# Start-up order, larger staging rings in the mixing stage, and engine balance of the first FFN pair

A Trainium2 kernel in Tile, reviewed for correctness before it was run.

## The reference

~~~python
import math, functools
import jax, jax.numpy as jnp
from jax import lax
import numpy as np
D_MODEL = 1024
BATCH = 1
SEQ = 512
DEPTH = 2
HEAD_DIM = 64
N_HEADS = 8
N_KV_GROUPS = 2
Q_W = N_HEADS * HEAD_DIM
KV_W = N_KV_GROUPS * HEAD_DIM
NSA_GATE_W = N_HEADS * 3
L_CMP = 32
CMP_STRIDE = 16
L_SEL = 64
N_TOPK = 16
W_WIN = 512
Q_BLK = 64
PHI_HIDDEN = 256
SGU_GROUPS = 8
SGU_HEAD = 64
SGU_W = SGU_GROUPS * SGU_HEAD
CHUNK = 128
D_FF = 2816
ROPE_THETA = 10000.0
EPS = 1e-6
NEG_INF = -1e30
FORCE = 1e9
IN_WIDTHS = (Q_W, KV_W, KV_W, KV_W, KV_W, KV_W, KV_W, NSA_GATE_W, 2 * SGU_W, D_MODEL, D_MODEL)
IN_SPLITS = tuple(int(s) for s in np.cumsum(IN_WIDTHS)[:-1])
IN_TOTAL = int(sum(IN_WIDTHS))
kernel_name = "hybrid_nsa_gmlp_macaron_trunk"
def rmsnorm(x, g):
    xf = x.astype(jnp.float32)
    y = xf * lax.rsqrt(jnp.mean(xf * xf, axis=-1, keepdims=True) + EPS)
    return (y * g.astype(jnp.float32)).astype(x.dtype)
def swiglu(h, w_gate_up, w_down):
    g, u = jnp.split(h @ w_gate_up, 2, axis=-1)
    return (jax.nn.silu(g) * u) @ w_down
def rope(x, pos):
    dh = x.shape[-1]
    inv = ROPE_THETA ** (-jnp.arange(0, dh, 2, dtype=jnp.float32) / dh)
    ang = pos.astype(jnp.float32)[:, None] * inv[None, :]
    cos = jnp.concatenate([jnp.cos(ang)] * 2, axis=-1)[:, None, :].astype(x.dtype)
    sin = jnp.concatenate([jnp.sin(ang)] * 2, axis=-1)[:, None, :].astype(x.dtype)
    x1, x2 = jnp.split(x, 2, axis=-1)
    return x * cos + jnp.concatenate([-x2, x1], axis=-1) * sin
def masked_softmax(s, mask):
    s = jnp.where(mask, s.astype(jnp.float32), NEG_INF)
    return jax.nn.softmax(s, axis=-1)
def nsa_attention(q, k_cmp, v_cmp, k_sel, v_sel, k_win, v_win, gates,
                  pos_k, pos_v, phik1, phik2, phiv1, phiv2):
    B, S, H, Dh = q.shape
    G = N_KV_GROUPS
    HPG = H // G
    scale = Dh ** -0.5
    n_cmp = (S - L_CMP) // CMP_STRIDE + 1
    n_sel = S // L_SEL
    n_topk = min(N_TOPK, n_sel)
    tok_idx = jnp.arange(n_cmp)[:, None] * CMP_STRIDE + jnp.arange(L_CMP)[None, :]
    def compress(kv, pe, w1, w2):
        blk = kv[:, tok_idx] + pe[None, None, :, None, :]
        flat = blk.transpose(0, 1, 3, 2, 4).reshape(B, n_cmp, G, L_CMP * Dh)
        return jax.nn.gelu(flat @ w1) @ w2
    cmp_start = jnp.arange(n_cmp) * CMP_STRIDE
    cmp_end = cmp_start + (L_CMP - 1)
    kc = rope(compress(k_cmp, pos_k, phik1, phik2), cmp_end)
    vc = compress(v_cmp, pos_v, phiv1, phiv2)
    sel_start = jnp.arange(n_sel) * L_SEL
    ov = jnp.minimum(cmp_start[:, None] + L_CMP, sel_start[None, :] + L_SEL) - \
        jnp.maximum(cmp_start[:, None], sel_start[None, :])
    sel_map = (jnp.clip(ov, 0) / L_CMP).astype(jnp.float32)
    ksb = k_sel.reshape(B, n_sel, L_SEL, G, Dh).transpose(0, 3, 1, 2, 4)
    vsb = v_sel.reshape(B, n_sel, L_SEL, G, Dh).transpose(0, 3, 1, 2, 4)
    kwp = jnp.pad(k_win, ((0, 0), (W_WIN, 0), (0, 0), (0, 0)))
    vwp = jnp.pad(v_win, ((0, 0), (W_WIN, 0), (0, 0), (0, 0)))
    bi = jnp.arange(B)[:, None, None, None]
    gi = jnp.arange(G)[None, :, None, None]
    blk_ids = jnp.arange(n_sel)
    def q_block(qb):
        q0 = qb * Q_BLK
        t = q0 + jnp.arange(Q_BLK)
        qh = lax.dynamic_slice_in_dim(q, q0, Q_BLK, axis=1).reshape(B, Q_BLK, G, HPG, Dh)
        gb = lax.dynamic_slice_in_dim(gates, q0, Q_BLK, axis=1).reshape(B, Q_BLK, G, HPG, 3)
        s = jnp.einsum('bqghd,bngd->bghqn', qh, kc) * scale
        valid = cmp_end[None, :] <= t[:, None]
        p_cmp = masked_softmax(s, valid) * jnp.any(valid, axis=-1)[:, None]
        o_cmp = jnp.einsum('bghqn,bngd->bqghd', p_cmp.astype(vc.dtype), vc)
        imp = jnp.einsum('bghqn,nj->bgqj', p_cmp, sel_map)
        cur = t // L_SEL
        imp = jnp.where(blk_ids[None, :] == cur[:, None], FORCE,
                        jnp.where(blk_ids[None, :] > cur[:, None], -FORCE, imp))
        _, idx = lax.top_k(imp, n_topk)
        ks = ksb[bi, gi, idx]
        vs = vsb[bi, gi, idx]
        kpos = idx[..., None] * L_SEL + jnp.arange(L_SEL)
        smask = (kpos <= t[:, None, None]).reshape(B, G, 1, Q_BLK, n_topk * L_SEL)
        s = jnp.einsum('bqghd,bgqkld->bghqkl', qh, ks) * scale
        p = masked_softmax(s.reshape(B, G, HPG, Q_BLK, n_topk * L_SEL), smask)
        o_sel = jnp.einsum('bghqx,bgqxd->bqghd', p.astype(vs.dtype),
                           vs.reshape(B, G, Q_BLK, n_topk * L_SEL, Dh))
        kw = lax.dynamic_slice_in_dim(kwp, q0, W_WIN + Q_BLK, axis=1)
        vw = lax.dynamic_slice_in_dim(vwp, q0, W_WIN + Q_BLK, axis=1)
        wpos = q0 - W_WIN + jnp.arange(W_WIN + Q_BLK)
        d = t[:, None] - wpos[None, :]
        wmask = (d >= 0) & (d < W_WIN) & (wpos[None, :] >= 0)
        s = jnp.einsum('bqghd,bkgd->bghqk', qh, kw) * scale
        p = masked_softmax(s, wmask)
        o_win = jnp.einsum('bghqk,bkgd->bqghd', p.astype(vw.dtype), vw)
        o = gb[..., 0:1] * o_cmp + gb[..., 1:2] * o_sel + gb[..., 2:3] * o_win
        return o.reshape(B, Q_BLK, H * Dh)
    out = lax.map(q_block, jnp.arange(S // Q_BLK))
    return out.transpose(1, 0, 2, 3).reshape(B, S, H * Dh)
def spatial_gating(uv, norm_g, w_s, b_s):
    u, v = jnp.split(jax.nn.gelu(uv), 2, axis=-1)
    v = rmsnorm(v, norm_g)
    B, S, _ = v.shape
    v = v.reshape(B, S // CHUNK, CHUNK, SGU_GROUPS, SGU_HEAD)
    ws = w_s * jnp.tril(jnp.ones((CHUNK, CHUNK), w_s.dtype))
    v = jnp.einsum('gts,bcsgd->bctgd', ws, v) + b_s.T[None, None, :, :, None]
    return u * v.reshape(B, S, SGU_W)
def setup_inputs(seed: int = 0) -> dict:
    key = jax.random.key(seed)
    ks = jax.random.split(key, 24)
    f32 = jnp.float32
    def nrm(k, shape, scale):
        return jax.random.normal(k, shape, f32) * scale
    def gain(k, shape):
        return 1.0 + 0.01 * jax.random.normal(k, shape, f32)
    L = DEPTH
    return {
        "x": jax.random.normal(ks[0], (BATCH, SEQ, D_MODEL), f32),
        "ffn1_norm": gain(ks[1], (L, D_MODEL)),
        "ffn1_w_gate_up": nrm(ks[2], (L, D_MODEL, 2 * D_FF), D_MODEL ** -0.5),
        "ffn1_w_down": nrm(ks[3], (L, D_FF, D_MODEL), D_FF ** -0.5),
        "mix_norm": gain(ks[4], (L, D_MODEL)),
        "w_in": nrm(ks[5], (L, D_MODEL, IN_TOTAL), D_MODEL ** -0.5),
        "cmp_pos_k": nrm(ks[6], (L, L_CMP, HEAD_DIM), 0.1),
        "cmp_pos_v": nrm(ks[7], (L, L_CMP, HEAD_DIM), 0.1),
        "phi_k_w1": nrm(ks[8], (L, L_CMP * HEAD_DIM, PHI_HIDDEN), (L_CMP * HEAD_DIM) ** -0.5),
        "phi_k_w2": nrm(ks[9], (L, PHI_HIDDEN, HEAD_DIM), PHI_HIDDEN ** -0.5),
        "phi_v_w1": nrm(ks[10], (L, L_CMP * HEAD_DIM, PHI_HIDDEN), (L_CMP * HEAD_DIM) ** -0.5),
        "phi_v_w2": nrm(ks[11], (L, PHI_HIDDEN, HEAD_DIM), PHI_HIDDEN ** -0.5),
        "sgu_norm": gain(ks[12], (L, SGU_W)),
        "sgu_w_s": nrm(ks[13], (L, SGU_GROUPS, CHUNK, CHUNK), CHUNK ** -0.5),
        "sgu_b_s": gain(ks[14], (L, SGU_GROUPS, CHUNK)),
        "proj_a": nrm(ks[15], (L, Q_W, D_MODEL), Q_W ** -0.5),
        "proj_b": nrm(ks[16], (L, SGU_W, D_MODEL), SGU_W ** -0.5),
        "w_out": nrm(ks[17], (L, D_MODEL, D_MODEL), D_MODEL ** -0.5),
        "ffn2_norm": gain(ks[18], (L, D_MODEL)),
        "ffn2_w_gate_up": nrm(ks[19], (L, D_MODEL, 2 * D_FF), D_MODEL ** -0.5),
        "ffn2_w_down": nrm(ks[20], (L, D_FF, D_MODEL), D_FF ** -0.5),
        "final_norm": gain(ks[21], (D_MODEL,)),
    }
def reference(x, ffn1_norm, ffn1_w_gate_up, ffn1_w_down, mix_norm, w_in,
              cmp_pos_k, cmp_pos_v, phi_k_w1, phi_k_w2, phi_v_w1, phi_v_w2,
              sgu_norm, sgu_w_s, sgu_b_s, proj_a, proj_b, w_out,
              ffn2_norm, ffn2_w_gate_up, ffn2_w_down, final_norm):
    B, S, _ = x.shape
    pos = jnp.arange(S)
    for l in range(DEPTH):
        x = x + 0.5 * swiglu(rmsnorm(x, ffn1_norm[l]), ffn1_w_gate_up[l], ffn1_w_down[l])
        h = rmsnorm(x, mix_norm[l])
        (q, kc, vc, ksel, vsel, kwin, vwin, g_nsa, uv, g_a, g_b) = \
            jnp.split(h @ w_in[l], IN_SPLITS, axis=-1)
        q = rope(q.reshape(B, S, N_HEADS, HEAD_DIM), pos)
        kv = lambda t: t.reshape(B, S, N_KV_GROUPS, HEAD_DIM)
        y_a = nsa_attention(
            q, kv(kc), kv(vc), rope(kv(ksel), pos), kv(vsel), rope(kv(kwin), pos), kv(vwin),
            jax.nn.sigmoid(g_nsa).reshape(B, S, N_HEADS, 3),
            cmp_pos_k[l], cmp_pos_v[l], phi_k_w1[l], phi_k_w2[l], phi_v_w1[l], phi_v_w2[l])
        y_b = spatial_gating(uv, sgu_norm[l], sgu_w_s[l], sgu_b_s[l])
        merged = jax.nn.sigmoid(g_a) * (y_a @ proj_a[l]) + jax.nn.sigmoid(g_b) * (y_b @ proj_b[l])
        x = x + merged @ w_out[l]
        x = x + 0.5 * swiglu(rmsnorm(x, ffn2_norm[l]), ffn2_w_gate_up[l], ffn2_w_down[l])
    return rmsnorm(x, final_norm)
_first_inputs = setup_inputs
def setup_inputs(seed=0):
    import zlib
    import numpy as np
    out = dict(_first_inputs(seed))
    spreads = {}
    factors = {'ffn1_norm': 8.0,
     'mix_norm': 7.945,
     'cmp_pos_k': 8.0,
     'cmp_pos_v': 2.991,
     'sgu_norm': 8.0,
     'sgu_b_s': 8.0,
     'ffn2_norm': 8.0,
     'final_norm': 5.477}
    for name, (base, spread) in spreads.items():
        noise = np.random.default_rng([zlib.crc32(name.encode()), seed]).standard_normal(out[name].shape)
        drawn = base * np.exp(spread * noise) if base else spread * noise
        out[name] = __import__('jax').numpy.asarray(drawn.astype(out[name].dtype))
    for name, factor in factors.items():
        out[name] = (out[name] * factor).astype(out[name].dtype)
    return out
_narrow_inputs = setup_inputs
def setup_inputs(seed=0):
    out = dict(_narrow_inputs(seed))
    wider = {'cmp_pos_v': 12.0,
     'sgu_norm': 6.95,
     'sgu_b_s': 4.69,
     'ffn2_norm': 5.51,
     'final_norm': 6.15}
    for name, times in wider.items():
        mean = out[name].mean()
        out[name] = (mean + times * (out[name] - mean)).astype(out[name].dtype)
    return out
_drawn_inputs = setup_inputs
def setup_inputs(seed=0):
    import zlib
    import numpy as np
    out = dict(_drawn_inputs(seed))
    spreads = {}
    factors = {}
    for name, (base, spread) in spreads.items():
        noise = np.random.default_rng([zlib.crc32(name.encode()), seed]).standard_normal(out[name].shape)
        drawn = base * np.exp(spread * noise) if base else spread * noise
        out[name] = __import__('jax').numpy.asarray(drawn.astype(out[name].dtype))
    for name, factor in factors.items():
        out[name] = (out[name] * factor).astype(out[name].dtype)
    return out
~~~

## The kernel before

This version passed the check below.

Parts that the change does not touch are left out, as marked.

~~~python
import math
from contextlib import ExitStack
import numpy as _np
import concourse.bass as bass
import concourse.tile as tile
from concourse import mybir
from concourse._compat import with_exitstack
F32 = mybir.dt.float32
F32R = mybir.dt.float32r
AF = mybir.ActivationFunctionType
ALU = mybir.AluOpType
AX = mybir.AxisListType
PSUM = bass.MemoryType.PSUM
P = 128
S = 512
KD = 8
NT = 4
DEPTH = 2
NG = (3 * DEPTH + 1) * KD
CHUNKS = ((0, 6), (6, 12), (12, 18), (18, 22))
LAG = 1
AHEAD = 100
WARM = 10
FIRST, LATER = 4, 3
def SEVEN(j, begins):
    return j % 3 < 2 and (FIRST if begins else LATER) <= j < 21
NEG = -1e30
EPS = 1e-6
C_ID, C_MASK, C_CM, C_VAL, C_COSC, C_SINC, C_TRI, C_END = 0, 128, 640, 696, 697, 729, 761, 889
T_KC, T_VC, T_KSEL, T_KWIN, T_Q, T_GB, T_GA = 0, 1, 2, 3, 4, 8, 16
SBUF_COST = {"DVE": (154, 1.05), "ACT": (205, 0.835), "POOL": (150, 3.2)}
TABLES = {AF.Silu: 1, AF.Gelu_apprx_tanh: 2, AF.Exp: 3, AF.Tanh: 3, AF.Sqrt: 4}
class View:
    def __init__(self, buf, steps, ids, parts, dtype, gen):
        self.buf, self.steps, self.ids, self.parts, self.dtype, self.gen = buf, steps, ids, parts, dtype, gen
# ... lines 36 to 42 left out
    def __getitem__(self, key):
        key = key if isinstance(key, tuple) else (key,)
        first, rest = key[0], key[1:]
        a, b, _ = first.indices(self.parts[1] - self.parts[0])
        parts = (self.parts[0] + a, self.parts[0] + b)
        return self._with(lambda ap: ap[key], self.ids[rest] if rest else self.ids, parts)
    def rearrange(self, text, **sizes):
        left, right = (side.split() for side in text.replace("(", " ( ").replace(")", " ) ").split("->"))
        assert left[0] == "p" and right[0] == "p"
        def groups(words):
            out, cur = [], None
            for w in words[1:]:
                if w == "(":
                    cur = []
                elif w == ")":
                    out.append(cur)
                    cur = None
                elif cur is not None:
                    cur.append(w)
                else:
                    out.append([w])
            return out
        lg, rg = groups(left), groups(right)
# ... lines 66 to 106 left out
class Recorder:
    def __init__(self, nc):
        self.nc, self.ops, self.rings, self.bias, self.ahead, self.serial = nc, [], {}, {}, 0, 0
        self.real = {"PE": nc.tensor, "DVE": nc.vector, "ACT": nc.scalar, "POOL": nc.gpsimd, "SP": nc.sync}
    def ring(self, tag, n, cols, dtype=F32, psum=False):
        self.rings[tag] = [[(Buffer(f"{tag}_{k}", cols, dtype, psum), 0) for k in range(n)], 0, cols, dtype]
    def over(self, tag, places, cols, dtype=F32):
        self.rings[tag] = [places, 0, cols, dtype]
    def tile(self, tag, shape):
# ... lines 116 to 175 left out
    def order(self):
# ... lines 177 to 188 left out
        while len(out) < len(ops):
# ... lines 190 to 210 left out
            for u in users[i]:
                same = ops[u][0] == e
                ready[u] = max(ready[u], t + (busy if same and e != "SP" else lat + 70))
                left[u] -= 1
                if not left[u]:
                    cand[ops[u][0]].append(u)
        self.span = max(free.values())
        return out
    def issue(self, sbuf, psum):
        for places, *_ in self.rings.values():
            for b, _ in places:
                if b.log and b.ap is None:
                    b.ap = (psum if b.psum else sbuf).tile([P, b.cols], b.dtype, tag=b.name, name=b.name)
        for i in self.order():
            engine, op, args, kw, *_ = self.ops[i]
            args = [v.real() if isinstance(v, View) else v for v in args]
            kw = {k: v.real() if isinstance(v, View) else v for k, v in kw.items()}
            getattr(self.real[engine], op)(*args, **kw)
@with_exitstack
def trunk(ctx: ExitStack, tc, d):
    rec = Recorder(tc.nc)
    act, vec, pool, pe, sync = (Engine(rec, e) for e in ("ACT", "DVE", "POOL", "PE", "SP"))
    act = act.activation
    for tag, n, cols in (("cst", 1, C_END), ("gains", 1, NG), ("pes", 1, 32), ("sgub", 1, DEPTH * 8),
                         ("ones", 1, P), ("x", 1, KD * S), ("rbc", 1, S), ("eps", 1, 1),
                         ("GN", 1, NT * 24), ("t", 4, S), ("tb", 2, S), ("pc", 1, 256), ("rcol", 2, 4), ("rhalf", 1, 4), ("ss", 1, 4), ("rv", 1, 4), ("sm4", 8, 4), ("sm8", 4, 8)):
        rec.ring(tag, n, cols)
    for tag, n, cols in (("VH", 1, NT * S), ("VL", 1, NT * S), ("kc", 1, P), ("vc", 1, 2 * P)):
        rec.ring(tag, n, cols, F32R)
    W = [Buffer(f"W{k}", 2048, F32, False) for k in range(5)]
    WH = [Buffer(f"WH{k}", 1024, F32R, False) for k in range(3)]
    WL = [Buffer(f"WL{k}", 1024, F32R, False) for k in range(3)]
    RB = [Buffer(f"RB{k}", 1024, F32R, False) for k in range(12)]
    V = [rec.rings[t][0][0][0] for t in ("VH", "VL")]
    G = Buffer("G", S, F32, False)
    YB = Buffer("YB", 2048, F32, False)
    rec.over("YA", [(YB, 0)], 2048)
    def units(*bufs):
        return [(b, c) for b in bufs for c in range(0, b.cols, 1024)]
    def halves(*bufs):
        return [(b, c) for b in bufs for c in range(0, b.cols, 512)]
    for tag, places, cols, dtype in (
            ("Xraw", [(W[0], 0), (W[1], 0)], 2048, F32), ("Fraw", units(W[0], W[1]), 1024, F32),
            ("S", [(W[2], 0)], 2048, F32), ("T32", [(W[3], 0)], 1024, F32), ("Txa", [(W[4], 0)], S, F32), ("Txb", [(W[4], 512)], S, F32), ("ss0", [(W[4], 1536)], S, F32),
            ("Fhi", units(*WH), 1024, F32R), ("Flo", units(*WL), 1024, F32R),
            ("F22h", halves(V[1])[:2], S, F32R), ("F22l", halves(V[1])[2:], S, F32R),
            ("raw", units(W[0], W[1])[:3], 1024, F32), ("whi", units(*WH), 1024, F32R), ("wlo", units(*WL)[:2], 1024, F32R),
            ("U", [(W[2], 0)], 2048, F32), ("pA", halves(W[3]), S, F32), ("pB", halves(W[4]), S, F32),
            ("ga", halves(W[1])[2:] + [(G, 0)], S, F32), ("diagh", [(WL[2], 0)], S, F32R), ("diagl", [(WL[2], 512)], S, F32R)):
        rec.over(tag, places, cols, dtype)
    for k in range(24):
        rec.over(f"R{k}", [(RB[k // 2], k % 2 * 512)], S, F32R)
    for k, place in enumerate([(b, 0) for b in RB[6:]] + units(V[0])):
        rec.over(("Th", "Tl")[k // 4] + str(k % 4), [place], 1024, F32R)
    rec.over("TT", units(YB), 1024)
    for k in range(KD):
        rec.ring(f"xh{k}", 1, S, F32R)
        rec.ring(f"xl{k}", 1, S, F32R)
    for k in range(8):
        rec.ring(f"b{k}", 1, S, F32, True)
    cst, gains, sgub, ones, rbc, eps = (
        rec.tile(t, [P, rec.rings[t][2]]) for t in ("cst", "gains", "sgub", "ones", "rbc", "eps"))
    x = rec.tile("x", [P, KD, S])
    pool.memset(ones, 1.0)
    pool.memset(eps, EPS)
    ident = cst[:, C_ID:C_ID + P]
    def bank(n, name):
        return rec.tile(f"b{n}", [P, S])
    def rt(n, name):
        return rec.tile(f"R{n}", [P, S])
    def tt(name):
        return rec.tile("t", [P, S])
    def small(cols, name):
        return rec.tile(f"sm{cols}", [P, cols])
    def f(ap):
        return ap.bitcast(F32)
    def split(hi, lo, src):
        act(hi, src, AF.Copy)
        vec.tensor_tensor(lo, src, f(hi), op=ALU.subtract)
    first = []
    def stage(src, n, mask=None):
        return load(src, n, mask)
    def load(src, n, mask=None):
        raw, hi, lo = (rec.tile(t, [P, 1024]) for t in st["rings"])
        rec.ahead = AHEAD
        sync.dma_start(raw[:, :n], src)
        if mask is not None:
            mask(raw)
        split(hi[:, :n], lo[:, :n], raw[:, :n])
        rec.ahead = 0
        return hi, lo
    def mm3(ps, lh, ll, rh, rl, start, stop):
        pe.matmul(ps, lhsT=lh, rhs=rh, start=start, stop=False)
        pe.matmul(ps, lhsT=lh, rhs=rl, start=False, stop=False)
        pe.matmul(ps, lhsT=ll, rhs=rh, start=False, stop=stop)
    def cols(n, first=0):
        return [slice(k * P, (k + 1) * P) for k in range(first, first + n)]
    def chain(ps, ops):
        n = len(ops)
        for k in range(n + LAG):
            if k < n:
                lh, _, rh, rl = ops[k]
                pe.matmul(ps, lhsT=lh, rhs=rh, start=k == 0, stop=False)
                pe.matmul(ps, lhsT=lh, rhs=rl, start=False, stop=False)
            if k >= LAG:
                _, ll, rh, _ = ops[k - LAG]
                pe.matmul(ps, lhsT=ll, rhs=rh, start=False, stop=k == n + LAG - 1)
    st = {"rings": ("Fraw", "Fhi", "Flo")}
    def norm_begin(gidx):
        st["g"] = gains[:, gidx * KD:(gidx + 1) * KD]
        st["xh"], st["xl"] = [None] * KD, [None] * KD
        st["Th"], st["Tl"] = [None] * 4, [None] * 4
        st["s"] = None
    def norm_square(k):
        if st["s"] is None:
            st["s"] = rec.tile("ss0", [P, S])
            act(st["s"], x[:, k, :], AF.Square)
        else:
            sq = tt("sq")
            act(sq, x[:, k, :], AF.Square)
            eng = pool if k < 6 else vec
            eng.tensor_tensor(st["s"], st["s"], sq, op=ALU.add)
    def norm_operand(k):
        g = st["g"][:, k:k + 1]
        xh = rec.tile(f"xh{k}", [P, S])
        xl = rec.tile(f"xl{k}", [P, S])
        st["xh"][k], st["xl"][k] = xh, xl
        act(xh, x[:, k, :], AF.Copy, scale=g)
        vec.scalar_tensor_tensor(xl, x[:, k, :], g, f(xh), op0=ALU.mult, op1=ALU.subtract)
    def norm_sums(q):
        t, xa, xb = rec.tile("T32", [P, 1024]), rec.tile("Txa", [P, S]), rec.tile("Txb", [P, S])
        act(xa, x[:, q, :], AF.Copy, scale=st["g"][:, q:q + 1])
        act(xb, x[:, q + 4, :], AF.Copy, scale=st["g"][:, q + 4:q + 5])
        n1, n2, t3, t4 = (t[:, n * 256:(n + 1) * 256] for n in range(4))
        vec.tensor_tensor(n1, xa[:, 0:256], xa[:, 256:512], op=ALU.subtract)
        vec.scalar_tensor_tensor(n2, xb[:, 256:512], -1.0, n1, op0=ALU.mult, op1=ALU.subtract)
        vec.tensor_tensor(t3, xb[:, 256:512], xa[:, 256:512], op=ALU.subtract)
        vec.scalar_tensor_tensor(t4, n2, -1.0, xb[:, 0:256], op0=ALU.mult, op1=ALU.subtract)
        st["Th"][q], st["Tl"][q] = rec.tile(f"Th{q}", [P, 1024]), rec.tile(f"Tl{q}", [P, 1024])
        split(st["Th"][q], st["Tl"][q], t)
    def norm_prep(k):
        norm_square(k)
        norm_operand(k)
    def rsqrt(out, src, scale):
        w = src.shape[1]
        hv, r0, t = small(4, "hv")[:, :w], small(4, "r0")[:, :w], small(4, "t")[:, :w]
        act(t, src, AF.Sqrt, scale=scale, bias=eps)
        vec.tensor_scalar(hv, src, -0.5 * scale, -0.5 * EPS, op0=ALU.mult, op1=ALU.add)
        vec.reciprocal(r0, t)
        vec.tensor_tensor(t, r0, r0, op=ALU.mult)
        vec.tensor_tensor(t, t, hv, op=ALU.mult)
        vec.scalar_tensor_tensor(out, t, 1.5, r0, op0=ALU.add, op1=ALU.mult)
    def norm_rows(ps, t0, n, more=None):
        for i in range(n):
            ti = slice((t0 + i) * P, (t0 + i + 1) * P)
            pe.matmul(ps[:, i:i + 1], lhsT=st["s"][:, ti], rhs=ones[:, 0:1], start=True, stop=more is None)
            if more is not None:
                pe.matmul(ps[:, i:i + 1], lhsT=more[:, ti], rhs=ones[:, 0:1], start=False, stop=True)
        rcol = rec.tile("rcol", [P, 4])
        rsqrt(rcol[:, 0:n], ps[:, 0:n], 1.0 / 1024.0)
        dg = tt("dg")
        vec.tensor_tensor(dg[:, 0:n * P].rearrange("p (i q) -> p i q", i=n),
                          ident.unsqueeze(1).to_broadcast([P, n, P]),
                          rcol[:, 0:n].unsqueeze(2).to_broadcast([P, n, P]), op=ALU.mult)
        pe.matmul(ps[:, 0:n * P], lhsT=ones, rhs=dg[:, 0:n * P], start=True, stop=True)
        return rcol
    def norm_finish(b):
        ps = bank(b, "ps_r")
        rcol = norm_rows(ps, 0, NT)
        vec.tensor_copy(rbc, ps)
        return rcol
    def pair_load(src):
        X = rec.tile("Xraw", [P, 2048])
        rec.ahead = AHEAD
        for k in range(2):
            sync.dma_start(X[:, k * 1024:(k + 1) * 1024], src[:, k * 1024:(k + 1) * 1024])
        rec.ahead = 0
        return X
    def pair_split(X, seven):
        names, rec.ahead = {}, AHEAD
        def part(src, keys):
            w = 512 * len(keys)
            hi, lo = (rec.tile(t, [P, w]) for t in (("Fhi", "Flo") if w > 512 else ("F22h", "F22l")))
            split(hi, lo, src)
            for n, key in enumerate(keys):
                names[key] = hi[:, n * 512:(n + 1) * 512], lo[:, n * 512:(n + 1) * 512]
        if not seven:
            part(X[:, 0:1024], ("22", "21"))
            part(X[:, 1024:2048], ("11", "12"))
# ... lines 400 to 402 left out
        Sm = rec.tile("S", [P, 2048])
        s4 = Sm.rearrange("p (a c) -> p a c", a=4)
        x4 = X.rearrange("p (a c) -> p a c", a=4)
        vec.tensor_tensor(s4[:, 0:4:3, :], x4[:, 0:3:2, :], x4[:, 1:2, :].to_broadcast([P, 2, 512]), op=ALU.add)
        vec.tensor_tensor(Sm[:, 512:1024], Sm[:, 0:512], X[:, 1024:1536], op=ALU.add)
        part(Sm[:, 0:1024], ("s1", "s2"))
        vec.tensor_tensor(Sm[:, 1024:1536], Sm[:, 512:1024], X[:, 1536:2048], op=ALU.add)
        part(Sm[:, 1024:2048], ("s4", "s3"))
        part(X[:, 0:512], ("22",))
        rec.ahead = 0
        return names
    nb = [0]
    def next_bank():
        nb[0] += 1
        return bank(nb[0] % 6, "ps_gu")
    def pair_plain(w):
        out = []
        for p, q in (("21", "22"), ("11", "12")):
            ps = next_bank()
            ops = []
            for k in range(KD):
                h, lo = w[p if k < 4 else q]
                c = slice(k % 4 * P, (k % 4 + 1) * P)
                ops.append((h[:, c], lo[:, c], st["xh"][k], st["xl"][k]))
            chain(ps, ops)
            out.append(ps)
        g, u = tt("g"), tt("u")
        vec.tensor_tensor(g, out[0], rbc, op=ALU.mult)
        act(g, g, AF.Silu)
        vec.tensor_tensor(u, out[1], rbc, op=ALU.mult)
        pool.tensor_tensor(u, u, g, op=ALU.mult)
        return u
    def pair_seven(w):
        xh, xl, Th, Tl = st["xh"], st["xl"], st["Th"], st["Tl"]
        def times(o, key, kind):
            h, lo = w[key]
            ops = []
            for k in range(4):
                cc = slice(k * P, (k + 1) * P)
                yh, yl, n = {"11": (xh[k], xl[k], 0), "21": (xh[k + 4], xl[k + 4], 0),
                             "22": (xh[k + 4], xl[k + 4], 1), "n1": (Th[k], Tl[k], 0), "n2": (Th[k], Tl[k], 1),
                             "t3": (Th[k], Tl[k], 2), "t4": (Th[k], Tl[k], 3)}[kind]
                t = slice(n * 256, (n + 1) * 256)
                ops.append((h[:, cc], lo[:, cc], yh[:, t], yl[:, t]))
            chain(o, ops)
        def two(v):
            return v.unsqueeze(1).to_broadcast([P, 2, 256])
        def half(v):
            return v.rearrange("p (a c) -> p a c", a=2)
        A, B, C, D = (next_bank() for _ in range(4))
        s1, TT = tt("s1")[:, 0:256], rec.tile("TT", [P, 1024])
        L, R = TT[:, 0:512], TT[:, 512:1024]
        times(A[:, 0:256], "11", "11")
        act(s1, A[:, 0:256], AF.Copy)
        times(B[:, 0:256], "12", "21")
        times(B[:, 256:512], "s2", "n2")
# ... lines 459 to 466 left out
        for v, r in ((L, rbc[:, 0:256]), (R, rbc[:, 256:512])):
            pool.tensor_tensor(half(v), half(v), two(r), op=ALU.mult)
        u = tt("u")
        t4 = TT.rearrange("p (a b c) -> p a b c", a=2, b=2)
        act(t4[:, :, 1, :], t4[:, :, 1, :], AF.Silu, scale=-1.0)
        pool.tensor_tensor(half(u), t4[:, :, 0, :], t4[:, :, 1, :], op=ALU.mult)
        return u
    def ffn(gu, dn, l, gnext):
        st["rings"] = ("Fraw", "Fhi", "Flo")
        norm_finish(7)
        for c0, c1 in CHUNKS:
            hh, hl = [], []
            for j in range(c0, c1):
                seven = SEVEN(j, gnext == 1)
                w = first.pop() if first else pair_split(pair_load(gu[l, j]), seven)
                u = (pair_seven if seven else pair_plain)(w)
                if j == 0:
                    for q in range(4):
                        norm_sums(q)
                h = rt(2 * (j % 6), "hh")
                lo = rt(2 * (j % 6) + 1, "hl")
                split(h, lo, u)
                hh.append(h)
                hl.append(lo)
            last = c1 == 22
            final = last and gnext == 3 * DEPTH
            nk, fin = c1 - c0, []
            if last:
                norm_begin(gnext)
            for dd in range(KD):
                wh, wl = stage(dn[l, dd, :, c0 * P:c1 * P], nk * P)
                if final and dd == KD - 1:
                    act(small(4, "warm")[:, 0:1], st["s"][:, 0:1], AF.Sqrt)
                ps = bank(6 + dd % 2, "ps_dn")
                for lo, hi in ((0, 256), (256, S)) if final and dd == KD - 1 else ((0, S),):
                    ts = slice(lo, hi)
                    if lo:
                        ps = bank(5, "ps_dn")
                    chain(ps[:, ts], [(wh[:, c], wl[:, c], hh[k][:, ts], hl[k][:, ts])
                                      for k, c in enumerate(cols(nk))])
                    vec.scalar_tensor_tensor(x[:, dd, ts], ps[:, ts], 0.5, x[:, dd, ts], op0=ALU.mult, op1=ALU.add)
                    if final and dd == KD - 1:
                        if lo == 0:
                            sq = tt("sq")
# ... lines 511 to 513 left out
                    if final:
                        act(x[:, dd, ts], x[:, dd, ts], AF.Copy, scale=st["g"][:, dd:dd + 1])
                    if final and dd == KD - 1:
                        fin.append(bank(len(fin), "ps_f"))
                        norm_rows(fin[-1], lo // P, 2, sq)
                if last and not final:
                    norm_prep(dd)
            for half, ps in enumerate(fin):
                store(half, ps)
    def store(half, ps):
        o = rec.tile(("U", "YA")[half], [P, KD, 256])
        for q in range(4):
            k = slice(q * 2, q * 2 + 2)
            vec.tensor_tensor(o[:, k, :], x[:, k, half * 256:half * 256 + 256],
                              ps[:, 0:256].unsqueeze(1).to_broadcast([P, 2, 256]), op=ALU.mult)
            sync.dma_start(d["out"][half, q], o[:, k, :])
    def proj(l, t, b):
        wh, wl = stage(d["wA"][l, t], 1024)
        ps = bank(b, "ps_in")
        chain(ps, [(wh[:, c], wl[:, c], st["xh"][k], st["xl"][k]) for k, c in enumerate(cols(KD))])
        return ps
    def proj_tok(l, src, w, kper, banks):
        pss = [bank(b, "ps_tok") for b in banks]
        yield pss
        k = 0
        while k < KD:
            n = min(kper, KD - k)
            wh, wl = stage(src[l, :, k * w:(k + n) * w], n * w)
            for i in range(NT):
                for q in range(n):
                    ti = slice(i * P, (i + 1) * P)
                    xh, xl = st["xh"][k + q][:, ti], st["xl"][k + q][:, ti]
                    h, lo = wh[:, q * w:(q + 1) * w], wl[:, q * w:(q + 1) * w]
                    o = pss[i][:, :w]
                    pe.matmul(o, lhsT=xh, rhs=h, start=(k + q == 0), stop=False)
                    pe.matmul(o, lhsT=xh, rhs=lo, start=False, stop=False)
                    pe.matmul(o, lhsT=xl, rhs=h, start=False, stop=(k + q == KD - 1))
            k += n
            yield pss
    def swap_halves(rot, src, n):
        for a in range(4):
            b = a ^ 1
            act(rot[a * 32:(a + 1) * 32, :n], src[b * 32:(b + 1) * 32, :n], AF.Copy)
    def mix(l, gnext):
        st["rings"] = ("raw", "whi", "wlo")
        rcol = norm_finish(7)
        diag = [rec.tile("diagh", [P, S]), rec.tile("diagl", [P, S])]
        for t in diag:
            pool.memset(t.bitcast(F32), 0.0)
        rhalf = rec.tile("rhalf", [P, 4])
        vec.tensor_scalar(rhalf, rcol, 0.5, None, op0=ALU.mult)
        pes = rec.tile("pes", [P, 32])
        sync.dma_start(pes, d["pes"][l])
        KC = rec.tile("kc", [P, 2, 2, 32])
        VC = rec.tile("vc", [P, 2, P])
        pool.memset(f(KC), 0.0)
        def windows(which, tile_id, b, fs0):
            ps = proj(l, tile_id, b)
            fs = [rec.tile(f"R{fs0 + a}", [P, 4, P]) for a in range(4)]
            for a in range(4):
                pool.memset(f(fs[a][:, :, 31::32]), 0.0)
            pe_c = pes[:, which * 16:(which + 1) * 16]
            for g in range(2):
# ... lines 577 to 589 left out
        def phi(which, fs, bphi):
            hid = bank(bphi, "ps_phi")[:, 0:256]
            yield
            for a in range(4):
                wh, wl = stage(d["phi1"][l, which, :, a * 1024:(a + 1) * 1024], 1024)
                for m in range(4):
                    c = slice(m * 256, (m + 1) * 256)
                    pe.matmul(hid, lhsT=fs[a][:, m, :], rhs=wh[:, c], start=(a + m == 0), stop=False)
                    pe.matmul(hid, lhsT=fs[a][:, m, :], rhs=wl[:, c], start=False, stop=(a + m == 6))
                yield
            t0 = tt("t0")
            hs, hl_ = t0[0:64, 0:256], t0[0:64, 256:512]
            act(hl_, hid[64:128, :], AF.Copy)
            vec.tensor_tensor(hs, hid[0:64, :], hl_, op=ALU.add)
            act(hs, hs, AF.Gelu_apprx_tanh)
            pt = bank(bphi, "ps_hT")
            for c in range(2):
                pe.transpose(pt[:, c * 64:(c + 1) * 64], t0[0:64, c * P:(c + 1) * P], ident[0:64, 0:64])
            ht = rt(22, "ht")
            hth, htl = ht[:, 0:P], ht[:, P:2 * P]
# ... lines 610 to 612 left out
            if which == 0:
# ... lines 614 to 619 left out
                def gn(ap):
                    return ap.rearrange("p (g n) -> p g n", n=32)
                def tab(c0):
                    return cst[:, c0:c0 + 32].unsqueeze(1).to_broadcast([P, 2, 32])
                vec.tensor_tensor(gn(kr[:, 0:64]), gn(o), tab(C_COSC), op=ALU.mult)
# ... lines 625 to 643 left out
        U = rec.tile("U", [P, NT, S])
        VG = rec.tile("YA", [P, NT, S])
        VH = rec.tile("VH", [P, NT, S])
        VL = rec.tile("VL", [P, NT, S])
        gB = rec.tile("ga", [P, S])
        sync.dma_start(gB, d["sgug"][l])
        ss, rv = rec.tile("ss", [P, 4]), rec.tile("rv", [P, 4])
# ... lines 651 to 665 left out
        cosr = rec.tile("ga", [P, S])
        sinr = rec.tile("ga", [P, S])
# ... lines 668 to 679 left out
        KH, KL, QS = [], [], [None] * 8
        def key(br, b):
# ... lines 682 to 690 left out
            KH.append(a)
            KL.append(lo)
        def query(t, b):
            qr = roped(T_Q + t, b)
            for g in range(2):
                own, oth = slice(g * 64, g * 64 + 64), slice(64 - g * 64, 128 - g * 64)
                q = rt(t + 4 * g, "qs")
                act(q[own, :], qr[own, :], AF.Copy)
                vec.tensor_tensor(q[oth, :], qr[own, :], f(q[own, :]), op=ALU.subtract)
                QS[t + 4 * g] = q
        nb = [0]
        def fbank():
            nb[0] += 1
            return 5 + nb[0] % 3
        def tril(raw):
            r3 = raw.rearrange("p (g t) -> p g t", g=8)
            vec.tensor_tensor(r3, r3, cst[:, C_TRI:C_TRI + P].unsqueeze(1).to_broadcast([P, 8, P]), op=ALU.mult)
        Y = {}
        def spatial():
            wh, wl = stage(d["wsT"][l], 1024, mask=tril)
            for g in range(8):
                ps = bank(fbank(), "ps_sg")
                c = slice(g * P, (g + 1) * P)
                fs = slice(g * 64, (g + 1) * 64)
                mm3(ps[:, 0:256], wh[:, c], wl[:, c], VH[:, :, fs], VL[:, :, fs], True, True)
                vec.scalar_tensor_tensor(U[:, :, fs], ps[:, 0:256].rearrange("p (c e) -> p c e", c=4),
                                         sgub[:, l * 8 + g:l * 8 + g + 1], U[:, :, fs], op0=ALU.add, op1=ALU.mult)
                if g % 2:
                    yield
            Y["h"] = rec.tile("VH", [P, NT, S])
            Y["l"] = rec.tile("VL", [P, NT, S])
            for k in range(4):
                pt = bank(fbank(), "ps_yt")
                for c in range(NT):
                    pe.transpose(pt[:, c * P:(c + 1) * P], U[:, c, k * P:(k + 1) * P], ident)
                split(Y["h"][:, k, :], Y["l"][:, k, :], pt)
            yield
        up, phiv = proj_tok(l, d["wu"], 512, 2, (0, 1, 2, 3)), phi(1, fsv, 4)
        pu = next(up)
        next(phiv)
        for _ in range(4):
            next(up)
            next(phiv)
        next(phiv, None)
        for i in range(NT):
            act(U[:, i, :], pu[i], AF.Gelu_apprx_tanh, scale=rcol[:, i:i + 1])
        key(0, 6)
        key(1, 7)
        query(0, 0)
        query(1, 1)
        for _ in spatial():
            pass
        query(2, 2)
        query(3, 3)
        GN = rec.tile("GN", [P, NT, 24])
        V = []
        for pvv in proj_tok(l, d["wB"], 280, 3, (4, 5, 6, 7)):
            pass
        for i in range(NT):
            vf = tt("vf")
            act(vf[:, 0:256], pvv[i][:, 0:256], AF.Copy, scale=rcol[:, i:i + 1])
            act(GN[:, i, :], pvv[i][:, 256:280], AF.Tanh, scale=rhalf[:, i:i + 1])
            vec.tensor_scalar(GN[:, i, :], GN[:, i, :], 0.5, 0.5, op0=ALU.mult, op1=ALU.add)
            vt = rec.tile(f"R{14 + i}", [P, 4, P])
            v4 = vf[:, 0:256].rearrange("p (a e) -> p a e", a=4)
            split(vt[:, :, 0:64], vt[:, :, 64:128], v4)
            V.append(vt)
        YA = rec.tile("YA", [P, 4, S])
        cnt = {"s": 0, "t": 0}
        def sbank():
            cnt["s"] += 1
            return bank(cnt["s"] % 2, "ps_s")
        def tbank():
            cnt["t"] += 1
            return cnt["t"] % 2, bank(2 + cnt["t"] % 2, "ps_t")
        def transposed(cols):
            n, pt = tbank()
            for h in range(4):
                pe.transpose(pt[:, h * P:(h + 1) * P], cols[h], ident)
            ph, pl = rt(18 + 2 * n, "pth"), rt(19 + 2 * n, "ptl")
            split(ph, pl, pt)
            return ph, pl
        def transposed_cmp(pcg):
            n, pt = tbank()
            pe.transpose(pt[:, 0:P], pcg, ident)
            ph, pl = diag
            for h in range(4):
                r, c = slice(h * 32, (h + 1) * 32), slice(h * P, (h + 1) * P)
# ... lines 779 to 782 left out
        def probs_cmp(i):
            qi = slice(i * P, (i + 1) * P)
            pc = rec.tile("pc", [P, 256])
            pc3 = pc.rearrange("p (h n) -> p h n", h=8)
            ps = sbank()
            for h in range(8):
                pe.matmul(ps[:, h * 64:(h + 1) * 64], lhsT=QS[h][:, qi], rhs=KC[:, h // 4, :, :],
                          start=True, stop=True)
            ps4 = ps.rearrange("p (h s n) -> p h s n", h=8, s=2)
            vec.tensor_tensor(pc3, ps4[:, :, 0, :],
                              cst[:, C_CM + 24 - 8 * i:C_CM + 56 - 8 * i].unsqueeze(1).to_broadcast([P, 8, 32]), op=ALU.add)
            vec.tensor_tensor(pc3, pc3, ps4[:, :, 1, :], op=ALU.add)
            mx, sm = small(8, "mx"), small(8, "sm")
            vec.tensor_reduce(mx, pc3, axis=AX.X, op=ALU.max)
            vec.tensor_tensor(pc3, pc3, mx.unsqueeze(2).to_broadcast([P, 8, 32]), op=ALU.subtract)
            act(pc, pc, AF.Exp, scale=0.125)
            vec.tensor_reduce(sm, pc3, axis=AX.X, op=ALU.add)
            vec.reciprocal(sm, sm)
            vec.tensor_tensor(sm, sm, GN[:, i, :].rearrange("p (h b) -> p b h", b=3)[:, 0, :], op=ALU.mult)
            if i == 0:
                vec.tensor_scalar(sm, sm, cst[:, C_VAL:C_VAL + 1], None, op0=ALU.mult)
            vec.tensor_tensor(pc3, pc3, sm.unsqueeze(2).to_broadcast([P, 8, 32]), op=ALU.mult)
            return [pc[:, g * P:(g + 1) * P] for g in range(2)]
        def probs(i, g, br):
            L = (i + 1) * P
# ... lines 808 to 810 left out
            for h in range(4):
# ... lines 812 to 815 left out
                if h % per == 0:
                    tile_ = rec.tile("pA" if i < 2 or br else "pB", [P, S])
# ... lines 818 to 830 left out
        def attention():
            pcs = {}
            units = [(i, g, br) for i in reversed(range(NT)) for g in range(2) for br in (2, 0, 1)]
            def first(u):
                i, g, br = u
                if br < 2:
# ... lines 837 to 858 left out
            for n, (i, g, br) in enumerate(units):
# ... lines 860 to 863 left out
                if br == 2:
                    ph, pl = transposed_cmp(pr)
                    drain(0)
                    O = bank(4, "ps_o")
# ... lines 868 to 886 left out
        def ga_tile(dd):
            tas[dd] = rec.tile("ga", [P, S])
            gate_tile(T_GA + dd, tas[dd])
        def gb_pair(dd):
            tbs = [rec.tile("tb", [P, S]) for _ in range(2)]
# ... lines 892 to 898 left out
        def filler():
# ... lines 900 to 902 left out
            MB0 = rec.tile("U", [P, 4, S])
            for k in range(4):
                mb[k] = MB0[:, k, :]
            for dd in range(0, KD, 2):
                if dd >= 4:
                    mb[dd], mb[dd + 1] = rec.tile("pB", [P, S]), rec.tile("pB", [P, S])
# ... lines 909 to 915 left out
        AH = rec.tile("VH", [P, 4, S])
        AL = rec.tile("VL", [P, 4, S])
        for k in range(4):
            split(AH[:, k, :], AL[:, k, :], YA[:, k, :])
        for dd in range(KD):
            if dd % 2 == 0:
                wh, wl = stage(d["pa"][l, dd // 2], 1024)
# ... lines 923 to 925 left out
            if dd % 2:
                for t in range(dd + 2, min(dd + 4, KD)):
                    ga_tile(t)
        mh, ml = [], []
        for dd in range(KD):
            h = rec.tile(f"xh{dd}", [P, S])
            lo = rec.tile(f"xl{dd}", [P, S])
            split(h, lo, mb[dd])
            mh.append(h)
            ml.append(lo)
        norm_begin(gnext)
        for dd in range(KD):
            wh, wl = stage(d["wo"][l, dd], 1024)
            ps = bank(dd, "ps_wo")
            chain(ps, [(wh[:, c], wl[:, c], mh[k], ml[k]) for k, c in enumerate(cols(KD))])
            vec.scalar_tensor_tensor(x[:, dd, :], ps, 0.5, x[:, dd, :], op0=ALU.mult, op1=ALU.add)
        for dd in range(KD):
            norm_prep(dd)
    warm = rec.tile("sm8", [P, 8])
    act(warm[:, 0:1], ones[:, 0:1], AF.Copy)
    spare = bank(7, "ps_warm")
    for _ in range(WARM):
        pe.matmul(spare[:, 0:P], lhsT=ones, rhs=ones, start=True, stop=True)
    sync.dma_start(gains, d["gains"])
    raw0, w0 = rec.tile("Xraw", [P, 2048]), {}
    def piece(c0, keys):
        c = slice(c0, c0 + 512 * len(keys))
        sync.dma_start(raw0[:, c], d["gu1"][0, 0][:, c])
    def blocks(c0, keys):
        w = 512 * len(keys)
        hi, lo = (rec.tile(t, [P, w]) for t in (("Fhi", "Flo") if w > 512 else ("F22h", "F22l")))
        split(hi, lo, raw0[:, c0:c0 + w])
        for n, key in enumerate(keys):
            w0[key] = hi[:, n * 512:(n + 1) * 512], lo[:, n * 512:(n + 1) * 512]
    plan = ((0, 1, 512, ("21",)), (1, 4, 0, ("22",)), (4, KD, 1024, ("11", "12")))
    for k0, k1, c0, keys in plan:
        for k in range(k0, k1):
            sync.dma_start(x[:, k, :], d["x"][k])
        piece(c0, keys)
    sync.dma_start(cst, d["cst"])
    sync.dma_start(sgub, d["sgub"])
    norm_begin(0)
    for k0, k1, c0, keys in plan:
        for k in range(k0, k1):
            norm_operand(k)
        blocks(c0, keys)
    first.append(w0)
    for k in range(KD):
        norm_square(k)
    for l in range(DEPTH):
        ffn(d["gu1"], d["dn1"], l, 3 * l + 1)
        mix(l, 3 * l + 2)
        ffn(d["gu2"], d["dn2"], l, 3 * l + 3)
    sbuf = ctx.enter_context(tc.tile_pool(name="sbuf", bufs=1))
    psum = ctx.enter_context(tc.tile_pool(name="psum", bufs=1, space=PSUM))
    rec.issue(sbuf, psum)
def layout(inp):
    import numpy as np
    inp = {k: np.asarray(v) for k, v in inp.items()}
    L, A = DEPTH, {}
    A["x"] = inp["x"][0].T.reshape(KD, P, S)
    g = [inp[n][l] for l in range(L) for n in ("ffn1_norm", "mix_norm", "ffn2_norm")] + [inp["final_norm"]]
    A["gains"] = np.stack(g).reshape(NG, P).T
# ... lines 989 to 996 left out
    W = inp["w_in"]
# ... lines 998 to 1041 left out
def kernel(**inputs):
# ... lines 1043 to 1049 left out
    for name, a in layout(inputs).items():
        arrays[f"in_{name}_dram"] = a
        args[name] = nc.dram_tensor(f"in_{name}_dram", a.shape, _mybir.dt.from_np(a.dtype), kind="ExternalInput").ap()
    args["out"] = nc.dram_tensor("out_0_dram", (2, 4, P, 2, 256), F32, kind="ExternalOutput").ap()
# ... lines 1054 to 1059 left out
~~~

## The change

The change shortens the start of the kernel and deepens prefetch in the mixing stage. It drops the warm-up matmuls, brings in the constants after the first FFN pairs instead of ahead of them, and gives some of the first operand roundings to the Pool engine. It also orders the first pair's matmuls so that the low parts of x are needed last. In `mix`, weight staging borrows idle buffers (`raw5`, `whi5`, `wlo5`, `wlo3`) and temporaries borrow `W[4]`, and the diagonal tiles are set up only once their space is free again.

~~~diff
--- before.py
+++ after.py
@@ -19,9 +19,8 @@
 NG = (3 * DEPTH + 1) * KD
 CHUNKS = ((0, 6), (6, 12), (12, 18), (18, 22))
 LAG = 1
 AHEAD = 100
-WARM = 10
 FIRST, LATER = 4, 3
 def SEVEN(j, begins):
     return j % 3 < 2 and (FIRST if begins else LATER) <= j < 21
 NEG = -1e30
@@ -254,16 +253,19 @@
             ("S", [(W[2], 0)], 2048, F32), ("T32", [(W[3], 0)], 1024, F32), ("Txa", [(W[4], 0)], S, F32), ("Txb", [(W[4], 512)], S, F32), ("ss0", [(W[4], 1536)], S, F32),
             ("Fhi", units(*WH), 1024, F32R), ("Flo", units(*WL), 1024, F32R),
             ("F22h", halves(V[1])[:2], S, F32R), ("F22l", halves(V[1])[2:], S, F32R),
             ("raw", units(W[0], W[1])[:3], 1024, F32), ("whi", units(*WH), 1024, F32R), ("wlo", units(*WL)[:2], 1024, F32R),
+            ("raw5", units(W[0], W[1])[:3] + units(W[3]), 1024, F32), ("wlo3", units(*WL), 1024, F32R),
+            ("whi5", units(*WH, RB[0], RB[1]), 1024, F32R), ("wlo5", units(*WL, RB[2], RB[3]), 1024, F32R),
             ("U", [(W[2], 0)], 2048, F32), ("pA", halves(W[3]), S, F32), ("pB", halves(W[4]), S, F32),
             ("ga", halves(W[1])[2:] + [(G, 0)], S, F32), ("diagh", [(WL[2], 0)], S, F32R), ("diagl", [(WL[2], 512)], S, F32R)):
         rec.over(tag, places, cols, dtype)
     for k in range(24):
         rec.over(f"R{k}", [(RB[k // 2], k % 2 * 512)], S, F32R)
     for k, place in enumerate([(b, 0) for b in RB[6:]] + units(V[0])):
         rec.over(("Th", "Tl")[k // 4] + str(k % 4), [place], 1024, F32R)
     rec.over("TT", units(YB), 1024)
+    rec.over("tm", [p for p, *_ in [rec.rings["t"]]][0] + halves(W[4]), S)
     for k in range(KD):
         rec.ring(f"xh{k}", 1, S, F32R)
         rec.ring(f"xl{k}", 1, S, F32R)
     for k in range(8):
@@ -278,17 +280,17 @@
         return rec.tile(f"b{n}", [P, S])
     def rt(n, name):
         return rec.tile(f"R{n}", [P, S])
     def tt(name):
-        return rec.tile("t", [P, S])
+        return rec.tile(st["t"], [P, S])
     def small(cols, name):
         return rec.tile(f"sm{cols}", [P, cols])
     def f(ap):
         return ap.bitcast(F32)
     def split(hi, lo, src):
         act(hi, src, AF.Copy)
         vec.tensor_tensor(lo, src, f(hi), op=ALU.subtract)
-    first = []
+    first, after = [], []
     def stage(src, n, mask=None):
         return load(src, n, mask)
     def load(src, n, mask=None):
         raw, hi, lo = (rec.tile(t, [P, 1024]) for t in st["rings"])
@@ -314,9 +316,9 @@
                 pe.matmul(ps, lhsT=lh, rhs=rl, start=False, stop=False)
             if k >= LAG:
                 _, ll, rh, _ = ops[k - LAG]
                 pe.matmul(ps, lhsT=ll, rhs=rh, start=False, stop=k == n + LAG - 1)
-    st = {"rings": ("Fraw", "Fhi", "Flo")}
+    st = {"rings": ("Fraw", "Fhi", "Flo"), "t": "t"}
     def norm_begin(gidx):
         st["g"] = gains[:, gidx * KD:(gidx + 1) * KD]
         st["xh"], st["xl"] = [None] * KD, [None] * KD
         st["Th"], st["Tl"] = [None] * 4, [None] * 4
@@ -329,14 +331,17 @@
             sq = tt("sq")
             act(sq, x[:, k, :], AF.Square)
             eng = pool if k < 6 else vec
             eng.tensor_tensor(st["s"], st["s"], sq, op=ALU.add)
-    def norm_operand(k):
+    def norm_operand(k, other=None):
         g = st["g"][:, k:k + 1]
         xh = rec.tile(f"xh{k}", [P, S])
         xl = rec.tile(f"xl{k}", [P, S])
         st["xh"][k], st["xl"][k] = xh, xl
-        act(xh, x[:, k, :], AF.Copy, scale=g)
+        if other is None:
+            act(xh, x[:, k, :], AF.Copy, scale=g)
+        else:
+            other.tensor_scalar(xh, x[:, k, :], g, None, op0=ALU.mult)
         vec.scalar_tensor_tensor(xl, x[:, k, :], g, f(xh), op0=ALU.mult, op1=ALU.subtract)
     def norm_sums(q):
         t, xa, xb = rec.tile("T32", [P, 1024]), rec.tile("Txa", [P, S]), rec.tile("Txb", [P, S])
         act(xa, x[:, q, :], AF.Copy, scale=st["g"][:, q:q + 1])
@@ -414,18 +419,25 @@
     nb = [0]
     def next_bank():
         nb[0] += 1
         return bank(nb[0] % 6, "ps_gu")
-    def pair_plain(w):
+    def pair_plain(w, first_pair=False):
         out = []
         for p, q in (("21", "22"), ("11", "12")):
             ps = next_bank()
             ops = []
             for k in range(KD):
                 h, lo = w[p if k < 4 else q]
                 c = slice(k % 4 * P, (k % 4 + 1) * P)
                 ops.append((h[:, c], lo[:, c], st["xh"][k], st["xl"][k]))
-            chain(ps, ops)
+            if first_pair:
+                for n, (h, lo, yh, yl) in enumerate(ops):
+                    pe.matmul(ps, lhsT=h, rhs=yh, start=n == 0, stop=False)
+                    pe.matmul(ps, lhsT=lo, rhs=yh, start=False, stop=False)
+                for n, (h, lo, yh, yl) in enumerate(ops):
+                    pe.matmul(ps, lhsT=h, rhs=yl, start=False, stop=n == KD - 1)
+            else:
+                chain(ps, ops)
             out.append(ps)
         g, u = tt("g"), tt("u")
         vec.tensor_tensor(g, out[0], rbc, op=ALU.mult)
         act(g, g, AF.Silu)
@@ -478,12 +490,16 @@
             hh, hl = [], []
             for j in range(c0, c1):
                 seven = SEVEN(j, gnext == 1)
                 w = first.pop() if first else pair_split(pair_load(gu[l, j]), seven)
-                u = (pair_seven if seven else pair_plain)(w)
+                u = pair_seven(w) if seven else pair_plain(w, j == 0 and gnext == 1)
                 if j == 0:
                     for q in range(4):
                         norm_sums(q)
+                if after and j == 2:
+                    sync.dma_start(cst, d["cst"])
+                    sync.dma_start(sgub, d["sgub"])
+                    after.pop()
                 h = rt(2 * (j % 6), "hh")
                 lo = rt(2 * (j % 6) + 1, "hl")
                 split(h, lo, u)
                 hh.append(h)
@@ -554,13 +570,10 @@
         for a in range(4):
             b = a ^ 1
             act(rot[a * 32:(a + 1) * 32, :n], src[b * 32:(b + 1) * 32, :n], AF.Copy)
     def mix(l, gnext):
-        st["rings"] = ("raw", "whi", "wlo")
+        st["rings"], st["t"] = ("raw5", "whi5", "wlo5"), "tm"
         rcol = norm_finish(7)
-        diag = [rec.tile("diagh", [P, S]), rec.tile("diagl", [P, S])]
-        for t in diag:
-            pool.memset(t.bitcast(F32), 0.0)
         rhalf = rec.tile("rhalf", [P, 4])
         vec.tensor_scalar(rhalf, rcol, 0.5, None, op0=ALU.mult)
         pes = rec.tile("pes", [P, 32])
         sync.dma_start(pes, d["pes"][l])
@@ -735,8 +748,9 @@
         for i in range(NT):
             act(U[:, i, :], pu[i], AF.Gelu_apprx_tanh, scale=rcol[:, i:i + 1])
         key(0, 6)
         key(1, 7)
+        st["rings"] = ("raw5", "whi", "wlo3")
         query(0, 0)
         query(1, 1)
         for _ in spatial():
             pass
@@ -754,8 +768,12 @@
             vt = rec.tile(f"R{14 + i}", [P, 4, P])
             v4 = vf[:, 0:256].rearrange("p (a e) -> p a e", a=4)
             split(vt[:, :, 0:64], vt[:, :, 64:128], v4)
             V.append(vt)
+        st["rings"], st["t"] = ("raw", "whi", "wlo"), "t"
+        diag = [rec.tile("diagh", [P, S]), rec.tile("diagl", [P, S])]
+        for t in diag:
+            pool.memset(t.bitcast(F32), 0.0)
         YA = rec.tile("YA", [P, 4, S])
         cnt = {"s": 0, "t": 0}
         def sbank():
             cnt["s"] += 1
@@ -942,35 +960,27 @@
         for dd in range(KD):
             norm_prep(dd)
     warm = rec.tile("sm8", [P, 8])
     act(warm[:, 0:1], ones[:, 0:1], AF.Copy)
-    spare = bank(7, "ps_warm")
-    for _ in range(WARM):
-        pe.matmul(spare[:, 0:P], lhsT=ones, rhs=ones, start=True, stop=True)
     sync.dma_start(gains, d["gains"])
     raw0, w0 = rec.tile("Xraw", [P, 2048]), {}
-    def piece(c0, keys):
+    plan = ((0, 1, 512, ("21",)), (1, 4, 0, ("22",)), (4, KD, 1024, ("11", "12")))
+    for k0, k1, c0, keys in plan:
         c = slice(c0, c0 + 512 * len(keys))
+        for k in range(k0, k1):
+            sync.dma_start(x[:, k, :], d["x"][k])
         sync.dma_start(raw0[:, c], d["gu1"][0, 0][:, c])
-    def blocks(c0, keys):
+    norm_begin(0)
+    for k0, k1, c0, keys in plan:
         w = 512 * len(keys)
+        for k in range(k0, k1):
+            norm_operand(k, pool if k % 3 == 2 else None)
         hi, lo = (rec.tile(t, [P, w]) for t in (("Fhi", "Flo") if w > 512 else ("F22h", "F22l")))
         split(hi, lo, raw0[:, c0:c0 + w])
         for n, key in enumerate(keys):
             w0[key] = hi[:, n * 512:(n + 1) * 512], lo[:, n * 512:(n + 1) * 512]
-    plan = ((0, 1, 512, ("21",)), (1, 4, 0, ("22",)), (4, KD, 1024, ("11", "12")))
-    for k0, k1, c0, keys in plan:
-        for k in range(k0, k1):
-            sync.dma_start(x[:, k, :], d["x"][k])
-        piece(c0, keys)
-    sync.dma_start(cst, d["cst"])
-    sync.dma_start(sgub, d["sgub"])
-    norm_begin(0)
-    for k0, k1, c0, keys in plan:
-        for k in range(k0, k1):
-            norm_operand(k)
-        blocks(c0, keys)
     first.append(w0)
+    after.append(True)
     for k in range(KD):
         norm_square(k)
     for l in range(DEPTH):
         ffn(d["gu1"], d["dn1"], l, 3 * l + 1)
~~~

## The check

The check is the build for the chip, then a run in the instruction-level simulator with its race detector on. The run must end, and the outputs must be finite and agree with the reference within bounds. The ways it can end:

A. it passes
B. a data race: two accesses to the same memory (SBUF, PSUM or DRAM) that nothing orders, a PSUM bank conflict among them
C. a semaphore race: a wait that different increments can meet, or an increment or clear that is not ordered with a wait and can change what the wait sees
D. deadlock or hang: instructions wait on each other for ever, whether the build finds the cycle, the simulator stops, or the run times out
E. NaN or inf turns up in an output or on the way
F. wrong values: finite, but they differ from the reference by more than the check allows
G. a read of memory that was never written or still holds another tile's data, or an access out of bounds
H. the build refuses the kernel: no space, an operand or instruction that the hardware rules do not allow, or a check of the builder such as low-precision accumulation
I. the chip stops the program with an error

## The review, before the run

**Constants against their first reader (least trusted place).** `sync.dma_start(cst, d["cst"])` used to be recorded before `norm_begin(0)`. It is now recorded inside `ffn`, under `if after and j == 2:`, after three gate/up pairs. `cst` does not hold only tables for `mix`: `ident = cst[:, C_ID:C_ID + P]` is its first 128 columns.

`ffn` opens with `norm_finish(7)`, before the chunk loop. That calls `norm_rows(ps, 0, NT)`, which forms `dg` by multiplying `ident.unsqueeze(1).to_broadcast([P, n, P])` by `rcol`. The diff changes neither `norm_rows` nor `ident`. In the first FFN of layer 0, this VectorE read is therefore recorded before the only write of `cst` in the program.

Reordering does not rescue it. With the read recorded first, the DMA is a write after a read of the same buffer. Both the recorder and Tile must keep that order, so the load waits for the read and cannot supply it. `rec.ahead` is also 0 at that DMA. No memset touches `cst`.

The 128 × 128 identity is thus read while it has never been written. If the read is allowed, the simulator supplies NaN. `dg` becomes NaN, the matmul with `ones` spreads it over all 512 columns of bank 7, and `rbc` carries it into every pair. The tile also has no slot yet, since its first write comes later, so the build may object first.

**sgub.** It moved with `cst`, but its only visible reader is `spatial()` in `mix`. Safe.

**The `after` flag.** It is appended once, tested in the first FFN at j = 2 and popped there. One load of each tensor; safe.

**Warm-up removal.** Bank 7's first use becomes the `start=True` matmuls in `norm_rows`. Nothing read `spare`. Safe.

**First pair.** For each bank there are 8 × 2 matmuls with `yh`, then 8 with `yl`. `start` is set only at n = 0 of the first loop and `stop` only at n = 7 of the last. All 24 products of the three-term split are present. Safe.

**Pool rounding.** k = 2 and 5 use `pool.tensor_scalar(xh, x[:, k, :], g, None, op0=ALU.mult)`. All operands are in SBUF, so the Trainium skill's GPSIMD page, which denies that engine PSUM, is respected. `xl` still subtracts the actual `xh`. Safe.

**Staging rings.** `whi5` and `wlo5` add `RB[0..3]`, which are R0–R7. The visible users of R0–R7 in `mix` are the `query` tiles, `rt(t + 4 * g)`. The rings switch to `("raw5", "whi", "wlo3")` before `query(0, 0)`, and each staged weight is consumed within its own call. The visible V, `pth` and `ht` tiles sit at R14–R22. The window and key tile numbers are in left-out lines, so a little risk remains. `raw5` borrows `W[3]`, and `pA` takes it back only in attention.

**Diagonal tiles.** `wlo5` and `wlo3` use `WL[2]`, where `diagh` and `diagl` live. The memsets now come after the last wide ring is dropped and before `transposed_cmp` runs. Safe.

**Temporaries.** `tm` is the four `t` places plus four halves of `W[4]`, one of which holds `ss0`. The first `tm` tile, `dg`, takes a `t` place, and `ss0` is last read just before it. `st["t"]` returns to `"t"` before `pB` needs `W[4]`. Shared buffers are tracked by physical place. Safe.

**Semaphores.** Tile generates every semaphore, and the change writes none by hand.

The doubt left is the form of the report: a refused or unwritten read, or NaN seen downstream.

Chances: A 3%, B 1%, C 1%, D 4%, E 21%, F 3%, G 60%, H 6%, I 1%.

Forecast: G

## The result

The version read memory that it had not written, or went out of bounds.

~~~text
RuntimeError: Attempt to read data for sbuf tensor cst_0_63 (id: 6) accessed memory that's uninitialized
~~~

## The repair

A later version passed the same check. Against the failing version:

~~~diff
--- before.py
+++ after.py
@@ -490,19 +490,19 @@
             hh, hl = [], []
             for j in range(c0, c1):
                 seven = SEVEN(j, gnext == 1)
                 w = first.pop() if first else pair_split(pair_load(gu[l, j]), seven)
                 u = pair_seven(w) if seven else pair_plain(w, j == 0 and gnext == 1)
                 if j == 0:
                     for q in range(4):
                         norm_sums(q)
                 if after and j == 2:
-                    sync.dma_start(cst, d["cst"])
+                    sync.dma_start(cst[:, C_ID + P:], d["cst"][:, C_ID + P:])
                     sync.dma_start(sgub, d["sgub"])
                     after.pop()
                 h = rt(2 * (j % 6), "hh")
                 lo = rt(2 * (j % 6) + 1, "hl")
                 split(h, lo, u)
                 hh.append(h)
                 hl.append(lo)
             last = c1 == 22
             final = last and gnext == 3 * DEPTH
@@ -963,18 +963,19 @@
     act(warm[:, 0:1], ones[:, 0:1], AF.Copy)
     sync.dma_start(gains, d["gains"])
     raw0, w0 = rec.tile("Xraw", [P, 2048]), {}
     plan = ((0, 1, 512, ("21",)), (1, 4, 0, ("22",)), (4, KD, 1024, ("11", "12")))
     for k0, k1, c0, keys in plan:
         c = slice(c0, c0 + 512 * len(keys))
         for k in range(k0, k1):
             sync.dma_start(x[:, k, :], d["x"][k])
         sync.dma_start(raw0[:, c], d["gu1"][0, 0][:, c])
+    sync.dma_start(ident, d["cst"][:, C_ID:C_ID + P])
     norm_begin(0)
     for k0, k1, c0, keys in plan:
         w = 512 * len(keys)
         for k in range(k0, k1):
             norm_operand(k, pool if k % 3 == 2 else None)
         hi, lo = (rec.tile(t, [P, w]) for t in (("Fhi", "Flo") if w > 512 else ("F22h", "F22l")))
         split(hi, lo, raw0[:, c0:c0 + w])
         for n, key in enumerate(keys):
             w0[key] = hi[:, n * 512:(n + 1) * 512], lo[:, n * 512:(n + 1) * 512]
~~~

## Which parts matter

Each of these was run through the same check:

- only the part of the repair at lines 499 to 499 (from `sync.dma_start(cst, d["cst"])`) of the failing version: read memory that it had not written, or went out of bounds, as before
- only the part of the repair at lines 972 to 972 (from `norm_begin(0)`) of the failing version: passed the check

## Why

**The fault.** `cst` is one tile of 889 columns (`C_END`). Its first 128 columns are the identity: `ident = cst[:, C_ID:C_ID + P]`, with `C_ID` equal to 0. Before the change, `sync.dma_start(cst, d["cst"])` was recorded ahead of `norm_begin(0)`. The change moved it into `ffn`, under `if after and j == 2:`, behind the computation of three gate/up pairs (j = 0, 1, 2).

The identity is needed much earlier. `ffn` calls `norm_finish(7)` before its chunk loop. That calls `norm_rows(ps, 0, NT)`, which builds `dg` by multiplying `ident.unsqueeze(1).to_broadcast([P, n, P])` by `rcol`. A matmul with `ones` then turns `dg` into the row that `vec.tensor_copy(rbc, ps)` stores.

In code order, for the first FFN of layer 0:

1. The start-up code loads `gains`, `x` and `raw0`. Nothing there writes `cst`.
2. `norm_finish(7)` reads columns 0 to 127 of `cst`.
3. Only in the trip j = 2 is the DMA into `cst` recorded.

The read comes first, so the later DMA is a write after a read and cannot supply the data. The simulator refused a read of `cst_0_63` as uninitialised, which fits the VectorE multiply that forms `dg`. The build had already accepted the kernel.

**The repair.** The line `sync.dma_start(ident, d["cst"][:, C_ID:C_ID + P])`, placed before `norm_begin(0)`, removes the fault. It writes exactly the 128 columns that `norm_rows` reads, ahead of that read. Run alone on the failing version, it passed. This is a cure and not a silencing, because the real identity is in place when `dg` is built.

The other line, `sync.dma_start(cst[:, C_ID + P:], d["cst"][:, C_ID + P:])`, is not needed. Run alone, it failed as before, since it leaves the identity columns with no write at all. Its use beside the first line is to avoid loading those 128 columns twice. With the first line alone, the j = 2 DMA rewrites the identity with the same values.

The same runs locate the missing data. With only the early identity load, the other 761 columns still arrive at j = 2, and the check passes. So the late arrival of the mask, cosine, sine and triangle tables did no harm, and neither did that of `sgub`.

**What has nothing to do with it.** The repair leaves these parts of the change untouched, and the check passes with them: the removed warm-up matmuls, the first pair's matmul order, the Pool rounding in `norm_operand`, the rings `raw5`, `whi5`, `wlo5`, `wlo3` and `tm`, and the later creation of `diag`.

**What is not settled.** The message names the tensor but neither the instruction nor the columns. That the reader is the `dg` multiply follows from the code and from the part that passed. Most of the recorder's `order()` is left out, so the exact issue order is inferred. What the outputs would have been had the read gone through was not run.

## On a chip

Very likely harmful: by the code, the first norm would multiply `rcol` by whatever bytes lay in those columns, so `rbc` and everything computed from it would be wrong unless the bytes happened to be an identity, for instance one left by an earlier run. This rests on the code; nothing shown says what SBUF holds at that moment or that the chip would report the read.

## The review in hindsight

The review was right in both cause and letter. The deciding step was to ask what `cst` contains and who reads it first, instead of treating it as tables for `mix`: "`ident = cst[:, C_ID:C_ID + P]` is its first 128 columns". It then followed `norm_finish(7)` to `norm_rows` and saw that this call stands before the chunk loop that holds the moved DMA. It also closed off the idea that reordering could save the read, by noting that the later DMA is a write after a read.

Its places marked safe agree with the run: apart from the `cst` load under the `after` flag, the repair leaves them as they were, and the check passes.

Two small points remain. It offered that "the build may object first", because the tile would have no slot before its first write; the build let the kernel through and the refusal came at the read. It also stated that the recorder "must keep that order" although most of `order()` is left out; the outcome agrees with the statement, but the visible code does not prove it.

## What to carry to other kernels

When a load is moved later, list every slice and alias of its destination and find the first reader of each one, including readers inside helpers called before the new place. A tile that packs several constants is due when its earliest needed columns are read; here 128 of 889 columns were needed at once and the rest could wait. If the read is recorded before the only write, dependency tracking keeps it before the write and does not make the data arrive.
